# A change to a kernel

A Trainium2 kernel in raw Bass. Each change is traced through the code before it is run; then its result is given, and at the end why.

## The inputs

From the reference program:

~~~python
D_MODEL = 1024
BATCH = 1
SEQ = 512
DEPTH = 2
HEAD_DIM = 64
N_HEADS = D_MODEL // HEAD_DIM
N_KV_HEADS = 4
GRID_W = 64
NA_ROWS_MAX = 8
NA_COLS = 16
WINDOW = 128
BLOCK = 128
N_BUCKETS = 32
MAX_EXACT = 8
MAX_DISTANCE = 128
D_FF = 4 * D_MODEL
N_MIXERS = 2
N_A_LAYERS = (DEPTH + 1) // 2
N_B_LAYERS = DEPTH // 2
EPS = 1e-6
kernel_name = "hybrid_natten_swa_sqrelu_encoder"
_drawn_inputs = setup_inputs
def setup_inputs(seed: int = 0) -> dict:
    key = jax.random.key(seed)
    ks = jax.random.split(key, 14)
    f32 = jnp.float32
    D = D_MODEL
    kvd = N_KV_HEADS * HEAD_DIM
    res_scale = (2 * DEPTH) ** -0.5
    return {
        "x": jax.random.normal(ks[0], (BATCH, SEQ, D), f32),
        "mix_norm": 1.0 + 0.01 * jax.random.normal(ks[1], (DEPTH, D), f32),
        "mlp_norm": 1.0 + 0.01 * jax.random.normal(ks[2], (DEPTH, D), f32),
        "final_norm": 1.0 + 0.01 * jax.random.normal(ks[3], (D,), f32),
        "na_w_qkv": jax.random.normal(ks[4], (N_A_LAYERS, D, 3 * D), f32) * D ** -0.5,
        "na_rpb": 0.1 * jax.random.normal(ks[5], (N_A_LAYERS, N_HEADS, 2 * NA_ROWS_MAX - 1, 2 * NA_COLS - 1), f32),
        "na_w_o": jax.random.normal(ks[6], (N_A_LAYERS, D, D), f32) * D ** -0.5 * res_scale,
        "swa_w_qkv": jax.random.normal(ks[7], (N_B_LAYERS, D, D + 2 * kvd), f32) * D ** -0.5,
        "swa_sinks": 0.5 * jax.random.normal(ks[8], (N_B_LAYERS, N_HEADS), f32),
        "swa_w_o": jax.random.normal(ks[9], (N_B_LAYERS, D, D), f32) * D ** -0.5 * res_scale,
        "t5_rel_table": 0.1 * jax.random.normal(ks[10], (N_BUCKETS, N_HEADS), f32),
        "mlp_w_in": jax.random.normal(ks[11], (DEPTH, D, D_FF), f32) * D ** -0.5,
        "mlp_w_out": jax.random.normal(ks[12], (DEPTH, D_FF, D), f32) * D_FF ** -0.5 * res_scale,
    }
def setup_inputs(seed=0):
    import zlib
    import numpy as np
    out = dict(_drawn_inputs(seed))
    spreads = {}
    factors = {'mix_norm': 8.0,
     'mlp_norm': 6.749,
     'final_norm': 36.432,
     'na_rpb': 7.66,
     'swa_sinks': 8.0,
     't5_rel_table': 33.43}
    for name, (base, spread) in spreads.items():
        noise = np.random.default_rng([zlib.crc32(name.encode()), seed]).standard_normal(out[name].shape)
        drawn = base * np.exp(spread * noise) if base else spread * noise
        out[name] = __import__('jax').numpy.asarray(drawn.astype(out[name].dtype))
    for name, factor in factors.items():
        out[name] = (out[name] * factor).astype(out[name].dtype)
    return out
~~~

## The kernel

This version passes the check below. Parts that the changes do not touch are left out, as marked.

~~~python
import numpy as np
from contextlib import ExitStack
import concourse.bass as bass
from concourse import mybir
F32 = mybir.dt.float32
F32R = mybir.dt.float32r
ALU = mybir.AluOpType
ACT = mybir.ActivationFunctionType
P = 128
D, SEQ, FF = 1024, 512, 4096
HD, HEADS, KV = 64, 16, 4
ROWS, COLS = 8, 64
NA_COLS = 16
KT = D // P
PAIRS = HEADS // 2
QT = SEQ // P
BLOCKS = 8
CHUNK = BLOCKS * P
HALF = FF // 2 // P
EPS = 1e-6
LOWEST = -3.0e38
QC = COLS // QT
# ... lines 23 to 26 left out
RPB_R, RPB_C = 2 * ROWS - 1, 2 * NA_COLS - 1
PITCH = 64
BIAS_RUN = (ROWS - 1) * PITCH + BIASC
SW_FIRST = [0, 4, 1, 2, 3, 5]
SW_BLOCKS = [(0, 2), (0, 3), (1, 3), (2, 2)]
# ... lines 32 to 34 left out
UNIT = 6 * P
CH_NA, CH_NAO, CH_MLP0 = 0, 24, 32
CH_SW, CH_SWO, CH_MLP1 = 96, 108, 116
CHUNKS = 180
GR_NA, GR_NAO, GR_MLP0, GR_SW, GR_SWO, GR_MLP1 = 0, 24, 32, 80, 92, 100
# ... lines 40 to 45 left out
NA_EARLY = [(0, 8), (8, 14), (14, 20)]
SPLIT_AFTER = {0: 5, 2: 6, 4: 7, 6: 8, 7: 9}
UNITS_NA = 2 * PAIRS
TI_NA, TI_MLP0, TI_SW, TI_MLP1 = 0, 16, 48, 58
NORMS = 5
class At:
    def __init__(self, a, b=0, i=None):
        self.a, self.b, self.i = a, b, i
    def __add__(self, n):
        return At(self.a + n, self.b, self.i)
    def __mul__(self, n):
        return At(self.a * n, self.b * n, self.i)
    @property
    def v(self):
        return self.a if self.i is None or self.b == 0 else self.i * self.b + self.a
    @property
    def half(self):
        return At(self.a // 2, self.b // 2, self.i)
    @property
    def odd(self):
# ... lines 66 to 71 stand in the diff
            return ctx.enter_context(nc.sbuf_tensor(name, shape, dt))
        def sem(name):
            return ctx.enter_context(nc.semaphore(name))
# ... lines 75 to 78 left out
        u_hi, u_lo = sb("u_hi", [P, HALF, SEQ], F32R), sb("u_lo", [P, HALF, SEQ], F32R)
        k_hi, k_lo = sb("k_hi", [P, 2, SEQ], F32R), sb("k_lo", [P, 2, SEQ], F32R)
        v_parts = sb("v_parts", [P, 8, 2, 2, HD], F32R)
        v_quarters = v_parts[:].rearrange("p n h t d -> p n (h t) d")
        v_hi, v_lo = v_quarters[:, :, 0:4:3, :], v_quarters[:, :, 1:3, :]
        o_raw, o_tok = sb("o_raw", [P, 2, 2, HD]), sb("o_tok", [P, 2, 2, HD])
        pt_parts = sb("pt_parts", [P, 2, 8, P], F32R)
        pt_hi, pt_lo = pt_parts[:, 0, :, :], pt_parts[:, 1, :, :]
        bias = sb("bias_pairs", [P, 2, 2, ROWS * PITCH])
        probs = sb("probs", [P, 2 * UNIT])
        vT = sb("vT", [P, SEQ])
# ... lines 90 to 97 left out
        ident, ones = sb("ident", [P, P]), sb("ones", [P, P])
# ... lines 99 to 103 left out
        nmax, rsum = sb("nmax", [P, 2, QT]), sb("rsum", [P, 2, QT])
        esink, rden = sb("esink", [P, 2, QT]), sb("rden", [P, 2, 2, 2, 1])
# ... lines 106 to 108 left out
        acc = [ctx.enter_context(nc.psum_tensor(f"acc{n}", [P, SEQ], F32)) for n in range(2)]
        s_ps = ctx.enter_context(nc.psum_tensor("s_ps", [P, 2, 512], F32))
        pt_ps = ctx.enter_context(nc.psum_tensor("pt_ps", [P, 8, P], F32))
        om_ps = ctx.enter_context(nc.psum_tensor("om_ps", [P, 2, QT, P], F32))
        o_ps, misc_ps = om_ps[:, 0, :, :], om_ps[:, 1, :, :]
# ... lines 114 to 117 left out
        na_bias_landed = [sem("na_bias_landed0"), sem("na_bias_landed1")]
        t5_bias_landed = [sem("t5_bias_landed0"), sem("t5_bias_landed1")]
        y_stored, sinks_placed, rpb_reversed = sem("y_stored"), sem("sinks_placed"), sem("rpb_reversed")
        filled, pool_filled, ident_made = sem("filled"), sem("pool_filled"), sem("ident_made")
        t5_product, t5_cleared, t5_made = sem("t5_product"), sem("t5_cleared"), sem("t5_made")
        nsink_made = sem("nsink_made")
        w_hi_made, w_split, w_used = sem("w_hi_made"), sem("w_split"), sem("w_used")
        acc_taken = sem("acc_taken")
        early_done = sem("early_done")
        squared, tile_hi, tile_split = sem("squared"), sem("tile_hi"), sem("tile_split")
        x_prepared, h_split, sq_cleared = sem("x_prepared"), sem("h_split"), sem("sq_cleared")
        keys_doubled = sem("keys_doubled")
        idle_made, h_low, first_hi = sem("idle_made"), sem("h_low"), sem("first_hi")
        first_rstd_done, first_rstd_made = sem("first_rstd_done"), sem("first_rstd_made")
        stat_done, std_made, rstd_made = sem("stat_done"), sem("std_made"), sem("rstd_made")
# ... lines 133 to 139 stand in the diff
        first_logits, first_queries_hi = sem("first_logits"), sem("first_queries_hi")
        o_hi_made, o_split = sem("o_hi_made"), sem("o_split")
        y_made = sem("y_made")
        last_rstd_done = sem("last_rstd_done")
        half_tokens = [slice(0, SEQ // 2), slice(SEQ // 2, SEQ)]
# ... lines 145 to 149 left out
        def f32(ap):
            return ap.bitcast(F32)
# ... lines 152 to 161 left out
        def flat(t):
            return t.rearrange("p a b -> p (a b)")
        def rpb_rows(heads, r):
            first = rpb_dram[heads, 1 + PITCH * r:]
# ... lines 166 to 171 left out
        TOP, BOTTOM = slice(0, HD), slice(HD, P)
        na_probs = probs[:, 0:QT * ROWS * WC].rearrange("p (j n) -> p j n", j=QT)
        HEAD_ROWS = (TOP, BOTTOM)
# ... lines 175 to 180 left out
        def sw_probs(n, hh):
            blocks = SW_BLOCKS[n][1]
            at = (n % 2) * UNIT + blocks * P * hh
            return probs[:, at:at + blocks * P]
        def first_square(k):
            return probs[:, SEQ * (k % 3):SEQ * (k % 3 + 1)]
        def half_tiles(t, g):
# ... lines 188 to 193 stand in the diff
            return misc_ps if g else o_ps
        def sw_unit(p, n):
            return p * 4 + (UNITS_NA + n)
        block = ctx.enter_context(nc.Block())
        @block.sync
        def _(sp):
            def load_weights(c, place=None):
# ... lines 201 to 206 stand in the diff
            sp.dma_start(rpb_in[:], rpb).then_inc(rpb_landed, 16)
            load_weights(At(1))
            for k in range(2, KT):
                sp.dma_start(x[:, k, :], xT[k]).then_inc(x_landed[k], 16)
            load_weights(At(2))
            load_weights(At(3))
            with sp.Fori(2, CH_SW // 2) as i:
                for n in range(2):
# ... lines 215 to 221 stand in the diff
                sp.wait_ge(y_made, k + 1)
                sp.dma_start(out[k][:, half_tokens[0]], x[:, k, half_tokens[0]]).then_inc(y_stored, 16)
            for k in range(0, KT, 2):
                sp.wait_ge(y_made, KT + k + 2)
                sp.dma_start(out[k:k + 2, :, half_tokens[1]].rearrange("k p t -> p k t"),
                             x[:, k:k + 2, half_tokens[1]]).then_inc(y_stored, 16)
            sp.wait_ge(y_stored, 16 * (KT + KT // 2))
        @block.gpsimd
        def _(pool):
            nc.gpsimd.memset(rpb_pad[:], 0.0).then_inc(pool_filled, 1)
            nc.gpsimd.memset(ident[:], 0.0).then_inc(pool_filled, 1)
# ... lines 233 to 237 left out
            first = PITCH - NA_COLS - RPB_C
# ... lines 239 to 248 left out
            def masked_bias(pair, g):
# ... lines 250 to 253 left out
                for i in range(4):
                    rows, j = bias_rows(pair.odd, i // 2), 2 * g + i % 2
# ... lines 256 to 259 left out
            def split_weights(c):
                pool.wait_ge(w_hi_made, c + 1)
                pool.wait_ge(w_split, c)
                nc.gpsimd.tensor_tensor(w_lo[:, c % 2, :], w_raw[:, c % 2, :], f32(w_hi[:, c % 2, :]),
                                        ALU.subtract).then_inc(w_split, 1)
            def load_t5_bias(pair):
                heads = bass.ds((pair * 2).v, 2)
                for a in range(P // QC):
                    at = P - QC - QC * a
# ... lines 269 to 317 left out
        def _(pe):
# ... lines 319 to 326 left out
            def part(c, g, tile, ks, k0=0, first=True, last=True, taken=False, bank=None, weights=None):
                hi, lo = weights or (w_hi[:, c.odd, :], w_lo[:, c.odd, :])
                bank = acc[g.odd][:] if bank is None else bank
# ... lines 330 to 340 left out
            def early_part(ch, gr, heads_before, start, stop):
                heads = 0
                for n in range(start, stop):
                    (g, k), c, b = EARLY_BLOCKS[n], n // BLOCKS, slice(n % BLOCKS * P, (n % BLOCKS + 1) * P)
                    if n % BLOCKS == 0:
                        pe.wait_ge(w_split, ch + c + 1)
                    if k == 0 and g < 2:
                        pe.wait_ge(acc_taken, gr + g - 1)
                    if k == 0 and g == 2:
                        pe.wait_ge(logits_made, UNITS_NA + (4 * PAIRS if heads_before else 0))
                    if 2 * (k + 1) > heads:
                        heads = 2 * (k + 1)
                        pe.wait_ge(o_split, heads_before + heads)
                    bank = acc[g][:] if g < 2 else s_ps[:, g - 2, :]
                    odd = (ch + c) % 2
                    ins = product(bank, (w_hi[:, odd, b], w_lo[:, odd, b]), u_tile(k), k == 0, k == KT - 1)
                    if n % BLOCKS == BLOCKS - 1:
                        ins.then_inc(w_used, 1)
                    elif k == KT - 1:
                        ins.then_inc(early_done, 1)
# ... lines 361 to 397 left out
            def head_products(dst, queries, keys):
                parts = (((u_hi, k_hi), True, False), ((u_hi, k_lo), False, False), ((u_lo, k_hi), False, True))
# ... lines 400 to 414 left out
            def na_transpose(p, g):
                unit = p * 2 + g
                pe.wait_ge(probs_made, (unit + 1).v)
                if unit.a >= 1:
                    pe.wait_ge(pt_split, unit.v)
                for j in range(QT):
                    for b in range(2):
# ... lines 422 to 445 stand in the diff
                unit = p * 2 + g
                pe.wait_ge(pt_split, (unit + 1).v)
                pe.wait_ge(v_split, (p * 2 + 2).v)
# ... lines 449 to 456 left out
                ins.then_inc(pv_done, 1)
# ... lines 458 to 466 left out
            def na_step(m, dense=True):
                p, c, g = m + -1, m * 3 + CH_NA, m * 3 + GR_NA
                def dense_part(n, first=0, last=KT):
                    if dense:
                        part(c + n, g + n, h_tile, ALL[first:last])
                    else:
                        start, stop = NA_EARLY[n]
                        early_part(CH_NAO, GR_NAO, 0, start + first, min(start + last, stop))
# ... lines 475 to 481 left out
                na_scores(p, 1)
                dense_part(1)
                na_values(p, 0)
# ... lines 485 to 495 stand in the diff
                                     stop=True).then_inc(t5_product, 1)
                early_part(ch, gr, heads_before, LAST_OUT, len(EARLY_BLOCKS))
                for n in range(2):
                    pe.wait_ge(acc_taken, gr + n + 1)
                    part(At(ch + EARLY + n), At(gr + EARLY + n), u_tile, ALL, taken=True)
                for n in range(2, 4):
                    part(At(ch + EARLY + n), At(gr + EARLY + n), u_tile, ALL)
            def last_group(split):
                pe.wait_ge(tile_split, split + HALF)
                for n, t in enumerate(half_tokens):
                    pe.wait_ge(acc_taken, LAST_G + n - 1)
                    bank = acc[1 - n][:, t]
                    for c in range(2):
                        if n == 0:
                            pe.wait_ge(w_split, CHUNKS - 1 + c)
# ... lines 511 to 565 left out
            def sw_scores(p, n):
                if n == 0:
                    first = p.a == 0 and p.b == 0
                    pe.wait_ge(tile_split, TI_SW + 2 if first else (p + (TI_SW + 3)).v)
                    pe.wait_ge(keys_doubled, 2 if first else 4)
                pe.wait_ge(logits_made, sw_unit(p, n).v)
                kb, nb = SW_BLOCKS[n]
                for hh in range(2):
                    queries, keys = q_stack(p.odd, hh)[:, P * n:P * (n + 1)], slice(P * kb, P * (kb + nb))
                    nc.tensor.matmul(s_ps[:, hh, 0:nb * P], queries, k_stack_hi(p.odd, hh)[:, keys], start=True, stop=False)
                    ins = nc.tensor.matmul(s_ps[:, hh, 0:nb * P], queries, k_stack_lo(p.odd, hh)[:, keys], start=False,
                                           stop=True)
                ins.then_inc(scores_done, 1)
            def sw_transpose(p, n):
# ... lines 580 to 600 stand in the diff
                    pe.wait_ge(v_split, UNITS_NA + 1)
                transpose_v([vT[:, b * P:(b + 1) * P] for b in range(QT)])
            def sw_step(m, before=True, last=None):
                p, c, g = m + -1, m + (CH_SW + 4), m + (GR_SW + 4)
                def dense_part(n):
                    if last == 8:
                        early_part(CH_SWO, GR_SWO, HEADS, n + 4, n + 5)
                    elif n < 4:
                        part(c, g, h_tile, [4 + n])
                    elif last == 7:
                        early_part(CH_SWO, GR_SWO, HEADS, n - 4, n - 3)
                    else:
                        part(c + 1, g + 1, h_tile, [n - 4])
# ... lines 614 to 629 stand in the diff
            pe.wait_ge(ident_made, 1)
            first_groups()
            na_step(At(1))
            with pe.Fori(0, 3) as i:
# ... lines 634 to 640 stand in the diff
            part(At(CH_SW + 2), At(GR_SW + 2), h_tile, ALL)
            part(At(CH_SW + 3), At(GR_SW + 3), h_tile, range(4))
            sw_v_blocks(0)
            part(At(CH_SW + 3), At(GR_SW + 3), h_tile, range(4, 8))
# ... lines 645 to 649 left out
            pe.wait_ge(v_split, UNITS_NA + 2)
            sw_step(At(1), before=False)
            with pe.Fori(0, 2) as i:
                for n in range(2):
                    sw_step(At(2 + n, 2, i))
            sw_step(At(6))
# ... lines 656 to 666 stand in the diff
            def split_weights(c):
                if c.a >= 2:
                    act.wait_ge(w_used, (c + -1).v)
                act.wait_ge(w_landed[c.odd], ((c.half + 1) * 16).v)
                nc.scalar.copy(w_hi[:, c.odd, :], w_raw[:, c.odd, :]).then_inc(w_hi_made, 1)
# ... lines 672 to 681 left out
            def gain_of(n, k):
                at = k + KT * n
# ... lines 684 to 704 left out
            def tile_high(g, e, dst, square=None, order=None):
# ... lines 706 to 710 left out
                if order is not None:
                    dst, src = order[0](dst), order[1](src)
                nc.scalar.copy(dst, src).then_inc(tile_hi, 1)
            def queries_high(m):
                first = m.a == 0 and m.b == 0
                act.wait_ge(acc_taken, GR_SW + 2 if first else (m + (GR_SW + 5)).v)
                src = scaled[:, 1 if first else m.odd, :]
                nc.scalar.copy(q_stack(m.odd, 0)[TOP, :], src[TOP, :]).then_inc(first_queries_hi, 1)
                nc.scalar.copy(q_stack(m.odd, 1)[BOTTOM, :], src[BOTTOM, :]).then_inc(tile_hi, 1)
# ... lines 720 to 726 left out
            def v_high(batch, dst):
                act.wait_ge(vt_done, (batch + 1).v)
                nc.scalar.copy(dst, misc_ps[:].rearrange("p n (h d) -> p n h d", h=2)).then_inc(v_hi_made, 1)
# ... lines 730 to 732 left out
            def pt_high(unit, blocks):
                act.wait_ge(pt_done, (unit + 1).v)
                nc.scalar.copy(pt_hi[:, 0:blocks, :], pt_ps[:, 0:blocks, :]).then_inc(pt_hi_made, 1)
# ... lines 736 to 787 left out
            def output_projection(ch, gr, norm):
                split_weights(At(ch + EARLY))
                for k in range(KT):
                    prepare_x(norm, At(k), lambda: act.wait_ge(acc_taken, gr + k + 1))
                    if k in SPLIT_AFTER:
                        split_weights(At(ch + SPLIT_AFTER[k]))
                load_sqrt()
# ... lines 795 to 841 left out
            def sw_exp(p, n, hh):
# ... lines 843 to 845 left out
                else:
                    act.wait_ge(logits_made, (sw_unit(p, n) + 1).v)
# ... lines 848 to 850 left out
            def sw_sinks(p, g):
                if g == 0:
                    act.wait_ge(sinks_placed, (p + 1).v)
                for hh in range(2):
                    s = slice(2 * hh, 2 * hh + 2)
# ... lines 856 to 882 stand in the diff
            split_weights(At(0))
            act.wait_ge(gain_landed, 16)
            for k in range(KT):
# ... lines 886 to 902 left out
            deviation(2)
            split_weights(At(CH_SW + 2))
            keys_high(0)
# ... lines 906 to 916 stand in the diff
                    sw_step(At(2 + n, 2, i))
            sw_step(At(8), dense=False)
            sw_pt_high(At(7), 3)
            sw_o_high(At(7), 0)
# ... lines 921 to 925 left out
        def _(dve):
            def split_weights(c):
                dve.wait_ge(w_hi_made, (c + 1).v)
                nc.vector.tensor_tensor(w_lo[:, c.odd, :], w_raw[:, c.odd, :], f32(w_hi[:, c.odd, :]),
                                        ALU.subtract).then_inc(w_split, 1)
            def clear_squares(n):
                nc.vector.memset(sqsum[:], 0.0).then_inc(sq_cleared, 1)
            def finish_x(n, k):
# ... lines 934 to 942 left out
                nc.vector.tensor_tensor(sqsum[:], sqsum[:], probs[:, SEQ * k.odd:SEQ * (k.odd + 1)],
                                        ALU.add).then_inc(h_split, 1)
            def reciprocal_deviation(n):
                dve.wait_ge(std_made, n + 1)
                nc.vector.reciprocal(rstd[:], rstd[:]).then_inc(rstd_made, 1)
                dve.wait_ge(rstd_made, n + 1)
            def scale(c, g, dst, factor, op=ALU.mult, order=lambda t: t, bank=None):
                bank = acc[g.odd][:] if bank is None else bank
                dve.wait_ge(w_used, (c + 1).v)
                nc.vector.scalar_tensor_tensor(out=dst, in0=order(bank), scalar=factor,
                                               in1=order(rstd[:]), op0=op, op1=ALU.mult).then_inc(acc_taken, 1)
            def scale_tile(c, g, e, factor, op=ALU.mult):
                if e.a >= 2:
                    dve.wait_ge(tile_split, (e + -1).v)
                scale(c, g, scaled[:, e.odd, :], factor, op)
            def tile_low(e, dst, hi, order=(lambda t: t, lambda t: t)):
# ... lines 959 to 982 stand in the diff
                nc.vector.reciprocal(dens_of(rden, g), rsum[:, g, :]).then_inc(den_made, 1)
            def na_o_sum(p, g):
                unit = p * 2 + g
                dve.wait_ge(pv_done, (unit + 1).v)
                dve.wait_ge(o_shifted, (unit + 1).v)
                if unit.a >= 1:
                    dve.wait_ge(o_split, unit.v)
                nc.vector.tensor_tensor(o_t[TOP, :, :], om_ps[TOP, :, 0, :], o_far[TOP, :, :], ALU.add)
                nc.vector.tensor_tensor(o_t[BOTTOM, :, :], om_ps[BOTTOM, :, 3, :], o_far[BOTTOM, :, :],
                                        ALU.add).then_inc(o_added, 1)
                dve.wait_ge(o_added, (unit + 1).v)
                nc.vector.tensor_tensor(o_t[TOP, :, :], om_ps[TOP, :, 1, :], o_t[TOP, :, :], ALU.add)
                nc.vector.tensor_tensor(o_t[BOTTOM, :, :], om_ps[BOTTOM, :, 2, :], o_t[BOTTOM, :, :],
                                        ALU.add).then_inc(o_summed, 1)
# ... lines 997 to 1028 left out
            def first_tiles():
# ... lines 1030 to 1032 left out
                nc.vector.reciprocal(first_std[:], first_std[:]).then_inc(rstd_made, 1)
# ... lines 1034 to 1040 left out
            def na_step(m, dense=True, before=True):
                p, c, g = m + -1, m * 3 + CH_NA, m * 3 + GR_NA
                na_logits(p, 0)
                if not before:
                    split_weights(c + 1)
                else:
                    na_o_sum(p + -1, 1)
# ... lines 1048 to 1060 stand in the diff
                    tile_low(e, u_lo[:, 8 + m.odd, :], u_hi[:, 8 + m.odd, :], (in_tiles, by_tile))
                    e = m * 2 + (TI_NA + 1)
                    scale_tile(c + 1, g + 1, e, 1.0)
                    split_weights(c + 3)
# ... lines 1065 to 1076 left out
            def add_early(ch, done_before, k):
# ... lines 1078 to 1081 left out
                bank = acc[k][:] if k < 2 else s_ps[:, k - 2, :]
                nc.vector.tensor_tensor(x[:, k, :], bank, x[:, k, :], ALU.add).then_inc(acc_taken, 1)
            def output_projection(ch, gr, norm):
                def add(k):
                    if k < EARLY:
                        add_early(ch, 0 if norm == 1 else EARLY - 1, k)
                    else:
                        add_to_x(At(ch + k), At(gr + k), At(k))
                split_weights(At(ch + EARLY))
                add(0)
                for k in range(KT):
                    if k < EARLY - 1:
                        add(k + 1)
                    elif k >= EARLY:
                        add(k)
                    finish_x(norm, At(k))
                    if k in SPLIT_AFTER:
                        split_weights(At(ch + SPLIT_AFTER[k]))
            def last_norm():
                def add(n):
# ... lines 1102 to 1105 left out
                def reciprocal(n):
                    dve.wait_ge(std_made, NORMS + n)
                    nc.vector.reciprocal(last_std[:, n, :], last_std[:, n, :]).then_inc(rstd_made, 1)
                    dve.wait_ge(last_rstd_done, n + 1)
# ... lines 1110 to 1164 left out
            def sw_logits(p, n):
                unit = sw_unit(p, n)
                dve.wait_ge(scores_done, (unit + 1).v)
                if n == 0:
                    dve.wait_ge(t5_bias_landed[p.odd], ((p.half + 1) * (16 * P // QC)).v)
                    dve.wait_ge(sinks_placed, (p + 1).v)
                dve.wait_ge(pt_done, (unit + -1).v)
                dve.sem_inc(logits_begun, 1)
                kb, nb = SW_BLOCKS[n]
                at = (kb - n + 1) * P
                for hh in range(2):
                    ins = logits(sw_probs(n, hh), s_ps[:, hh, 0:nb * P], bias[:, p.odd, hh, at:at + nb * P], sw_nsink[:, p.odd, hh:hh + 1],
                                 n // 2, 2 * hh + n % 2)
# ... lines 1178 to 1199 stand in the diff
                scale_tile(m + (CH_SW + 4), m + (GR_SW + 4), m + (TI_SW + 2), HD ** -0.5)
            def queries_low(m):
                first = m.a == 0 and m.b == 0
                src = scaled[:, 1 if first else m.odd, :]
                for hh in range(2):
                    if hh == 0:
                        dve.wait_ge(first_queries_hi, (m + 1).v)
                    else:
                        dve.wait_ge(tile_hi, TI_SW + 2 if first else (m + (TI_SW + 3)).v)
                    own, other = HEAD_ROWS[hh], HEAD_ROWS[1 - hh]
                    ins = nc.vector.tensor_tensor(q_stack(m.odd, hh)[other, :], src[own, :],
                                                  f32(q_stack(m.odd, hh)[own, :]), ALU.subtract)
                ins.then_inc(tile_split, 1)
            def keys_low(kv):
                dve.wait_ge(tile_hi, TI_SW + 2 * kv + 1)
                for hh in range(2):
                    own = HEAD_ROWS[hh]
                    ins = nc.vector.tensor_tensor(k_stack_lo(kv, hh)[own, :], scaled[own, 0, :],
                                                  f32(k_stack_hi(kv, hh)[own, :]), ALU.subtract)
                ins.then_inc(tile_split, 1)
# ... lines 1220 to 1243 stand in the diff
            nc.vector.memset(eps[:], EPS).then_inc(filled, 1)
            dve.wait_ge(filled, 1)
            nc.vector.tensor_copy(idle_a[:], ones[:]).then_inc(idle_made, 1)
            nc.vector.tensor_copy(idle_b[:].rearrange("p (a b) -> p a b", a=QT),
                                  ones[:, None, :].to_broadcast([P, QT, P])).then_inc(idle_made, 1)
# ... lines 1249 to 1270 left out
            nc.vector.tensor_scalar(nsink[:], sink[:], -1.0, None, ALU.mult).then_inc(nsink_made, 1)
# ... lines 1272 to 1274 left out
            nc.vector.tensor_copy(t5_row[:, P - 1:P - 1 + RELS], flat(misc_ps[:])[0:HEADS, 0:RELS]).then_inc(t5_made, 1)
# ... lines 1276 to 1282 left out
            scale_first_queries()
            split_weights(At(CH_SW + 3))
            queries_low(At(0))
# ... lines 1286 to 1308 stand in the diff
            mlp(CH_MLP1, GR_MLP1, TI_MLP1, 3)
def blocks_of(w):
    k, m = w.shape
    t = w.reshape(k // P, P, m // P, P).transpose(2, 0, 1, 3).reshape(-1, BLOCKS, P, P)
# ... lines 1313 to 1339 left out
def kernel(x, mix_norm, mlp_norm, final_norm, na_w_qkv, na_rpb, na_w_o, swa_w_qkv, swa_sinks, swa_w_o,
# ... lines 1341 to 1348 left out
    sw_k, sw_v = sw[:, D:D + KV * HD], sw[:, D + KV * HD:]
    sw_kv = np.concatenate([sw_k[:, :P], sw_v[:, :P], sw_k[:, P:], sw_v[:, P:]], axis=1)
    sw_o = arr(swa_w_o)[0].reshape(HEADS, HD, D)[heads].reshape(D, D)
# ... lines 1352 to 1380 left out
~~~

## The check

Each version is built for the chip and then run in the instruction-level simulator with its race detector on. The run must end, and the outputs must be finite and agree with the reference within bounds. A version can fail by a data race, a semaphore race, a deadlock, NaN or inf, wrong values, a read of memory that it has not written, or a refusal by the build. The simulator fills memory that was never written with NaN and refuses most reads of bytes that still belong to an earlier tile.

## Change 1, to the kernel above

~~~diff
--- before.py
+++ after.py
@@ -66,6 +66,7 @@
         return self.a % 2
 def encoder(nc, xT, wstream, gains, rpb, sinks, rel_table, na_mask, onehot, out):
     t5_dram = nc.dram_tensor("t5_shifted", (QC, HEADS, T5_W), F32, kind="Internal").ap()
+    rden_dram = nc.dram_tensor("inverse_sums", (2, QT, P), F32, kind="Internal").ap()
     rpb_dram = nc.dram_tensor("rpb_reversed", (HEADS, RPB_R * PITCH), F32, kind="Internal").ap()
     with ExitStack() as ctx:
         def sb(name, shape, dt=F32):
@@ -133,7 +134,8 @@
         bias_made, logits_begun = sem("bias_made"), sem("logits_begun")
         scores_done, logits_made, probs_made = sem("scores_done"), sem("logits_made"), sem("probs_made")
         pt_done, pt_hi_made, pt_split, pv_done = sem("pt_done"), sem("pt_hi_made"), sem("pt_split"), sem("pv_done")
-        o_added, o_summed, ot_done, esink_made = sem("o_added"), sem("o_summed"), sem("ot_done"), sem("esink_made")
+        o_added, o_summed, esink_made = sem("o_added"), sem("o_summed"), sem("esink_made")
+        rden_stored, rden_landed = sem("rden_stored"), sem("rden_landed")
         vt_done, v_hi_made, v_split = sem("vt_done"), sem("v_hi_made"), sem("v_split")
         den_made, exp_made, na_first_logits = sem("den_made"), sem("exp_made"), sem("na_first_logits")
         o_shifted = sem("o_shifted")
@@ -188,6 +190,17 @@
             return by_tile(t)[:, 2 * g:2 * g + 2, :, :]
         def half_blocks(t, hh):
             return t[:, 256 * hh:256 * (hh + 1)]
+        sw_v = v_parts[:].rearrange("p n h t d -> p n (h t d)").rearrange("p n (t h d) -> p n t h d", t=2, h=2)
+        sw_v_hi, sw_v_lo = sw_v[:, :, 0, :, :], sw_v[:, :, 1, :, :]
+        sw_pt = u_lo[:, 10:16, :].rearrange("p a b -> p (a b)").rearrange("p (t b h u q) -> p t b h u q", t=2, b=3, h=2, u=2)
+        sw_rden = vT[:].rearrange("p (g n) -> p g n", g=2)
+        sw_o = o_tok[:].rearrange("p h j d -> p (h j d)")
+        def dens_of(t, g):
+            return t[:, g, :, :, :].rearrange("p a b c -> p (a b c)")
+        def sw_pt_part(t, n):
+            first, blocks = SW_BLOCKS[n]
+            first -= n // 2
+            return sw_pt[:, t, first:first + blocks, :, n % 2, :].rearrange("p b h q -> p (b h) q")
         def sw_unit_by(p, n, by):
             return p + (n + by) // 4, (n + by) % 4
         def sw_bank(g):
@@ -201,6 +214,20 @@
                 if c.a >= 2 or c.b:
                     sp.wait_ge(w_split, (c + -1).v)
                 sp.dma_start(w_raw[:, c.odd, :], wstream[c.v if place is None else place]).then_inc(w_landed[c.odd], 16)
+            def turn_inverse(p, g):
+                sp.wait_ge(den_made, (p * 4 + (HEADS + 2 * g + 2)).v)
+                if p.a >= 1:
+                    sp.wait_ge(o_summed, (p * 2 + (HEADS - 1 + g)).v)
+                sp.dma_start(rden_dram[g].rearrange("t q -> q t"), dens_of(rden, g), allow_slow_non_contiguous=True).then_inc(rden_stored, 16)
+                sp.wait_ge(rden_stored, (p * 32 + 16 * (g + 1)).v)
+                for hh in range(2):
+                    sp.dma_start(sw_rden[HEAD_ROWS[hh], g, :], rden_dram[g, 2 * hh:2 * hh + 2, :].rearrange("t q -> (t q)").partition_broadcast(HD)
+                                 ).then_inc(rden_landed, 16)
+            def sw_step(m, before=True):
+                if before:
+                    turn_inverse(m + -2, 1)
+                load_weights(m + (CH_SW + 7))
+                turn_inverse(m + -1, 0)
             load_weights(At(0))
             for k in range(2):
                 sp.dma_start(x[:, k, :], xT[k]).then_inc(x_landed[k], 16)
@@ -215,7 +242,12 @@
                     load_weights(At(n, 2, i))
             for n, place in enumerate(SW_FIRST):
                 load_weights(At(CH_SW + n), CH_SW + place)
-            with sp.Fori((CH_SW + len(SW_FIRST)) // 2, CHUNKS // 2) as i:
+            for n in range(6, 8):
+                load_weights(At(CH_SW + n))
+            for m in range(1, PAIRS + 1):
+                sw_step(At(m), before=m > 1)
+            turn_inverse(At(7), 1)
+            with sp.Fori((CH_SWO + 4) // 2, CHUNKS // 2) as i:
                 for n in range(2):
                     load_weights(At(n, 2, i))
             for k in range(KT):
@@ -422,24 +454,6 @@
                         ins = nc.tensor.transpose(pt_ps[:, 2 * j + b, :], na_probs[:, j, b * P:(b + 1) * P],
                                                   ident[:])
                 ins.then_inc(pt_done, 1)
-            def values(dst, tiles, v_blocks, hh):
-                last = len(tiles) - 1
-                for b, (t, n) in enumerate(zip(tiles, v_blocks)):
-                    def low():
-                        nc.tensor.matmul(dst[:, HD * hh:HD * (hh + 1)], pt_lo[:, t, :], v_hi[:, n, hh, :], start=False,
-                                         stop=False)
-                    if b:
-                        low()
-                    ins = nc.tensor.matmul(dst, pt_hi[:, t, :], v_parts[:, n, hh, :, :].rearrange("p a b -> p (a b)"),
-                                           start=b == 0, stop=b == last)
-                    if not b:
-                        low()
-                return ins
-            def transpose_o(done, bank):
-                pe.wait_ge(o_summed, (done + 1).v)
-                for jj in range(2):
-                    ins = nc.tensor.transpose(bank[:, jj, :], o_tok[:, jj, :, :].rearrange("p a b -> p (a b)"), ident[:])
-                ins.then_inc(ot_done, 1)
             def outputs_read(units):
                 pe.wait_ge(o_summed, units.v)
             def na_values(p, g):
@@ -485,11 +499,9 @@
                 na_transpose(p, 1)
                 dense_part(2)
                 na_values(p, 1)
-            def output_projection(ch, gr, heads_before, start, bank):
+            def output_projection(ch, gr, heads_before, start, with_table):
                 early_part(ch, gr, heads_before, start, LAST_OUT)
-                if bank is not None:
-                    transpose_o(At(heads_before + HEADS - 1), bank)
-                else:
+                if with_table:
                     pe.wait_ge(table_landed, 16 * 2)
                     outputs_read(At(UNITS_NA))
                     nc.tensor.matmul(flat(misc_ps[:])[0:HEADS, 0:RELS], table[:], onehot_sb[:], start=True,
@@ -580,21 +592,25 @@
                 unit = sw_unit(p, n)
                 pe.wait_ge(probs_made, (unit + 1).v)
                 pe.wait_ge(pt_split, unit.v)
-                at = 0
-                for hh in range(2):
-                    for b in range(SW_BLOCKS[n][1]):
-                        ins = nc.tensor.transpose(pt_ps[:, at, :], sw_probs(n, hh)[:, b * P:(b + 1) * P], ident[:])
-                        at += 1
+                for b in range(SW_BLOCKS[n][1]):
+                    for hh in range(2):
+                        ins = nc.tensor.transpose(pt_ps[:, 2 * b + hh, :], sw_probs(n, hh)[:, b * P:(b + 1) * P], ident[:])
                 ins.then_inc(pt_done, 1)
-            def sw_values(p, n):
-                kb, nb = SW_BLOCKS[n]
-                pe.wait_ge(pt_split, (sw_unit(p, n) + 1).v)
-                if n % 2 == 0:
-                    pe.wait_ge(o_split, (p * 2 + (HEADS - 1 + n // 2)).v)
-                for hh in range(2):
-                    ins = values(sw_bank(n // 2)[:, 2 * hh + n % 2, :], range(nb * hh, nb * hh + nb),
-                                 range(4 * p.odd + kb, 4 * p.odd + kb + nb), hh)
-                ins.then_inc(pv_done, 1)
+            def sw_values(p, g):
+                pe.wait_ge(pt_split, (sw_unit(p, 2 * g + 1) + 1).v)
+                pe.wait_ge(o_summed, (p * 2 + (HEADS - 1 + g)).v)
+                dst = flat(sw_bank(g)).rearrange("p (h u q) -> p h u q", h=2, u=2)
+                def products(b, units, start=False, stop=False):
+                    block = 4 * p.odd + g + b
+                    stationary = [t[:, block, :, :].rearrange("p h d -> p (h d)") for t in (sw_v_hi, sw_v_lo)]
+                    for n, (v, t) in enumerate(((0, 0), (0, 1), (1, 0))):
+                        ins = nc.tensor.matmul(dst[:, :, units, :], stationary[v], sw_pt[:, t, b, :, units, :],
+                                               start=start and n == 0, stop=stop and n == 2)
+                    return ins
+                both, only = ((0, 1), 2) if g == 0 else ((1, 2), 0)
+                products(both[0], slice(0, 2), start=True)
+                products(only, slice(1 - g, 2 - g))
+                products(both[1], slice(0, 2), stop=True).then_inc(pv_done, 2)
             def sw_v_blocks(kv):
                 pe.wait_ge(acc_taken, GR_SW + 2 * kv + 3)
                 if kv:
@@ -614,16 +630,14 @@
                 for n in range(4):
                     if before or n >= 1:
                         sw_transpose(*sw_unit_by(p, n, -1))
-                    if n == 0 and before:
-                        transpose_o(p * 2 + (HEADS - 2), sw_bank(0))
-                    if n == 2 and before:
-                        transpose_o(p * 2 + (HEADS - 1), sw_bank(1))
                     dense_part(2 * n)
-                    dense_part(2 * n + 1)
                     if n < 3 or last != 8:
                         sw_scores(*sw_unit_by(p, n, 1))
-                    if before or n >= 1:
-                        sw_values(*sw_unit_by(p, n, -1))
+                    dense_part(2 * n + 1)
+                    if n == 0 and before:
+                        sw_values(p + -1, 1)
+                    if n == 2:
+                        sw_values(p, 0)
             pe.wait_ge(idle_made, 2)
             keep_busy(12)
             pe.wait_ge(filled, 1)
@@ -634,7 +648,7 @@
                 for n in range(2):
                     na_step(At(2 + n, 2, i))
             na_step(At(8), dense=False)
-            output_projection(CH_NAO, GR_NAO, 0, NA_EARLY[-1][1], None)
+            output_projection(CH_NAO, GR_NAO, 0, NA_EARLY[-1][1], True)
             mlp(CH_MLP0, GR_MLP0, TI_MLP0, 1)
             part_after_norm(At(CH_SW), At(GR_SW), 2)
             part(At(CH_SW + 1), At(GR_SW + 1), h_tile, ALL)
@@ -656,11 +670,9 @@
             sw_step(At(7), last=7)
             sw_step(At(8), last=8)
             sw_transpose(At(7), 3)
-            early_part(CH_SWO, GR_SWO, HEADS, 12, 14)
-            transpose_o(At(2 * HEADS - 2), sw_bank(0))
-            early_part(CH_SWO, GR_SWO, HEADS, 14, 16)
-            sw_values(At(7), 3)
-            output_projection(CH_SWO, GR_SWO, HEADS, 2 * BLOCKS, sw_bank(1))
+            early_part(CH_SWO, GR_SWO, HEADS, 12, 16)
+            sw_values(At(7), 1)
+            output_projection(CH_SWO, GR_SWO, HEADS, 2 * BLOCKS, False)
             mlp(CH_MLP1, GR_MLP1, TI_MLP1, 3)
         @block.scalar
         def _(act):
@@ -856,27 +868,29 @@
                     ins = nc.scalar.activation(esink[:, g, s], nmax[:, g, s], ACT.Exp, bias=sw_sink[:, p.odd, hh:hh + 1])
                 ins.then_inc(esink_made, 1)
             def sw_pt_high(p, n):
-                pt_high(sw_unit(p, n), 2 * SW_BLOCKS[n][1])
+                act.wait_ge(pt_done, (sw_unit(p, n) + 1).v)
+                nc.scalar.copy(sw_pt_part(0, n), pt_ps[:, 0:2 * SW_BLOCKS[n][1], :]).then_inc(pt_hi_made, 1)
             def sw_o_high(p, g):
-                act.wait_ge(ot_done, (p * 2 + (g + 1)).v)
-                nc.scalar.copy(half_blocks(u_hi[:, p.v, :], g), flat(sw_bank(g)[:, 0:2, :])).then_inc(o_hi_made, 1)
+                act.wait_ge(o_summed, (p * 2 + (HEADS + g + 1)).v)
+                nc.scalar.copy(half_blocks(u_hi[:, p.v, :], g), sw_o).then_inc(o_hi_made, 1)
             def sw_step(m, before=True, dense=True):
                 p = m + -1
                 for n in range(4):
                     if before or n >= 1:
                         sw_pt_high(*sw_unit_by(p, n, -1))
+                    if n == 0 and before:
+                        sw_o_high(p + -1, 0)
+                    if n == 2 and dense:
+                        queries_high(m)
                     sw_exp(p, n, 0)
                     sw_exp(p, n, 1)
-                    if n % 2 == 1:
-                        sw_sinks(p, n // 2)
-                    if n == 0 and before:
-                        sw_o_high(p + -1, 0)
+                    if n == 1:
+                        sw_sinks(p, 0)
                     if n == 2 and before:
                         sw_o_high(p + -1, 1)
-                    if n == 2 and dense:
-                        queries_high(m)
                     if n == 3:
                         split_weights(m + (CH_SW + 6))
+                        sw_sinks(p, 1)
             act.dma_start(gain[:], gains).then_inc(gain_landed, 16)
             act.wait_ge(filled, 2)
             load_sqrt()
@@ -906,11 +920,11 @@
             split_weights(At(CH_SW + 3))
             queries_high(At(0))
             split_weights(At(CH_SW + 4))
-            v_high(At(UNITS_NA), v_hi[:, 0:4, :, :])
+            v_high(At(UNITS_NA), sw_v_hi[:, 0:4, :, :])
             split_weights(At(CH_SW + 5))
             keys_high(1)
             split_weights(At(CH_SW + 6))
-            v_high(At(UNITS_NA + 1), v_hi[:, 4:8, :, :])
+            v_high(At(UNITS_NA + 1), sw_v_hi[:, 4:8, :, :])
             sw_step(At(1), before=False)
             with act.Fori(0, 3) as i:
                 for n in range(2):
@@ -959,24 +973,14 @@
                 dve.wait_ge(tile_hi, (e + 1).v)
                 nc.vector.tensor_tensor(order[0](dst), order[1](scaled[:, e.odd, :]), order[0](f32(hi)),
                                         ALU.subtract).then_inc(tile_split, 1)
-            def v_low(batch, s):
+            def v_low(batch, hi, lo):
                 dve.wait_ge(v_hi_made, (batch + 1).v)
-                nc.vector.tensor_tensor(v_lo[:, s, :, :], misc_ps[:].rearrange("p n (h d) -> p n h d", h=2),
-                                        f32(v_hi[:, s, :, :]), ALU.subtract).then_inc(v_split, 1)
+                nc.vector.tensor_tensor(lo, misc_ps[:].rearrange("p n (h d) -> p n h d", h=2), f32(hi),
+                                        ALU.subtract).then_inc(v_split, 1)
             def pt_low(unit, blocks):
                 dve.wait_ge(pt_hi_made, (unit + 1).v)
                 nc.vector.tensor_tensor(pt_lo[:, 0:blocks, :], pt_ps[:, 0:blocks, :], f32(pt_hi[:, 0:blocks, :]),
                                         ALU.subtract).then_inc(pt_split, 1)
-            def o_sum(done, unit, g, bank, dens):
-                dve.wait_ge(pv_done, (unit + 1).v)
-                parts = bank[:].rearrange("p i (t d) -> p i d t", t=2)
-                dens(g)
-                nc.vector.tensor_reduce(o_raw[:].rearrange("p h j d -> p (h j) d"), parts, mybir.AxisListType.X, ALU.add).then_inc(o_added, 1)
-                dve.wait_ge(o_added, (done + 1).v)
-                nc.vector.tensor_tensor(o_tok[:].rearrange("p j h d -> p h j d"), o_raw[:],
-                                        rden[:, g, :, :, :].to_broadcast([P, 2, 2, HD]), ALU.mult).then_inc(o_summed, 1)
-            def dens_of(t, g):
-                return t[:, g, :, :, :].rearrange("p a b c -> p (a b c)")
             def na_inverse(p, g):
                 unit = p * 2 + g
                 dve.wait_ge(exp_made, (unit + 1).v)
@@ -1048,13 +1052,13 @@
                 na_inverse(p, 0)
                 if before:
                     na_o_low(p + -1, 1)
-                v_low(p * 2, slice(0, 4))
+                v_low(p * 2, v_hi[:, 0:4, :, :], v_lo[:, 0:4, :, :])
                 if dense:
                     e = m * 2 + TI_NA
                     scale_tile(c, g, e, HD ** -0.5)
                 na_logits(p, 1)
                 pt_low(p * 2, 8)
-                v_low(p * 2 + 1, slice(4, 8))
+                v_low(p * 2 + 1, v_hi[:, 4:8, :, :], v_lo[:, 4:8, :, :])
                 na_inverse(p, 1)
                 if dense:
                     split_weights(c + 2)
@@ -1178,22 +1182,28 @@
                     if hh == 0:
                         ins.then_inc(first_logits, 1)
                 ins.then_inc(logits_made, 1)
-            def sw_o_sum(p, g):
-                done = p * 2 + (HEADS + g)
-                def dens(g):
-                    dve.wait_ge(esink_made, (p * 2 + (g + 1)).v)
-                    nc.vector.tensor_tensor(dens_of(rden, g), rsum[:, g, :], esink[:, g, :], ALU.add).then_inc(den_made, 1)
-                    made = p * 4 + (HEADS + 2 * g)
-                    dve.wait_ge(den_made, (made + 1).v)
-                    nc.vector.reciprocal(dens_of(rden, g), dens_of(rden, g)).then_inc(den_made, 1)
-                    dve.wait_ge(den_made, (made + 2).v)
-                o_sum(done, sw_unit(p, 2 * g + 1), g, sw_bank(g), dens)
+            def sw_inverse(p, g):
+                made = p * 4 + (HEADS + 2 * g)
+                dve.wait_ge(esink_made, (p * 2 + (g + 1)).v)
+                nc.vector.tensor_tensor(dens_of(rden, g), rsum[:, g, :], esink[:, g, :], ALU.add).then_inc(den_made, 1)
+                dve.wait_ge(den_made, (made + 1).v)
+                nc.vector.reciprocal(dens_of(rden, g), dens_of(rden, g)).then_inc(den_made, 1)
             def sw_pt_low(p, n):
-                pt_low(sw_unit(p, n), 2 * SW_BLOCKS[n][1])
+                dve.wait_ge(pt_hi_made, (sw_unit(p, n) + 1).v)
+                nc.vector.tensor_tensor(sw_pt_part(1, n), pt_ps[:, 0:2 * SW_BLOCKS[n][1], :], f32(sw_pt_part(0, n)),
+                                        ALU.subtract).then_inc(pt_split, 1)
+            def sw_normalise(p, g):
+                dve.wait_ge(pv_done, (sw_unit(p, 2 * g + 1) + 1).v)
+                dve.wait_ge(rden_landed, (p * 64 + 32 * (g + 1)).v)
+                bank = flat(sw_bank(g)).rearrange("p (h n) -> p h n", h=2)
+                for hh in range(2):
+                    rows = HEAD_ROWS[hh]
+                    ins = nc.vector.tensor_tensor(sw_o[rows, :], bank[rows, hh, :], sw_rden[rows, g, :], ALU.mult)
+                ins.then_inc(o_summed, 1)
             def sw_o_low(p, g):
                 dve.wait_ge(o_hi_made, (p * 2 + (HEADS + g + 1)).v)
-                nc.vector.tensor_tensor(half_blocks(u_lo[:, p.v, :], g), flat(sw_bank(g)[:, 0:2, :]),
-                                        half_blocks(f32(u_hi[:, p.v, :]), g), ALU.subtract).then_inc(o_split, 1)
+                nc.vector.tensor_tensor(half_blocks(u_lo[:, p.v, :], g), sw_o, half_blocks(f32(u_hi[:, p.v, :]), g),
+                                        ALU.subtract).then_inc(o_split, 1)
             def scale_first_queries():
                 scale_tile(At(CH_SW + 1), At(GR_SW + 1), At(TI_SW + 1), HD ** -0.5)
             def scale_queries(m):
@@ -1220,24 +1230,28 @@
             def sw_step(m, before=True, dense=True):
                 p = m + -1
                 for n in range(4):
+                    if n == 0 and before:
+                        sw_normalise(p + -1, 0)
                     if before or n >= 1:
                         sw_pt_low(*sw_unit_by(p, n, -1))
+                    if n < 3 or dense:
+                        sw_logits(*sw_unit_by(p, n, 1))
+                    if n == 0 and before:
+                        sw_inverse(p + -1, 1)
                     if n == 0:
                         split_weights(m + (CH_SW + 5))
-                    if n == 1 and before:
-                        sw_o_sum(p + -1, 1)
-                    if n == 3:
-                        sw_o_sum(p, 0)
-                    if n < 3 or dense:
-                        sw_logits(*sw_unit_by(p, n, 1))
                     if n == 0 and before:
                         sw_o_low(p + -1, 0)
                     if n == 1 and dense:
                         scale_queries(m)
+                    if n == 1:
+                        sw_inverse(p, 0)
+                    if n == 2 and before:
+                        sw_normalise(p + -1, 1)
+                    if n == 2 and dense:
+                        queries_low(m)
                     if n == 2 and before:
                         sw_o_low(p + -1, 1)
-                    if n == 2 and dense:
-                        queries_low(m)
                     if n == 3 and not dense:
                         split_weights(m + (CH_SW + 6))
             nc.vector.memset(ones[:], 1.0).then_inc(filled, 1)
@@ -1286,23 +1300,25 @@
             dve.wait_ge(t5_stored, 16 * QC)
             scale(At(CH_SW + 2), At(GR_SW + 2), vT[:, :], 1.0)
             split_weights(At(CH_SW + 4))
-            v_low(At(UNITS_NA), slice(0, 4))
+            v_low(At(UNITS_NA), sw_v_hi[:, 0:4, :, :], sw_v_lo[:, 0:4, :, :])
             scale_tile(At(CH_SW + 3), At(GR_SW + 3), At(TI_SW + 2), 1.0)
             split_weights(At(CH_SW + 5))
             keys_low(1)
             dve.wait_ge(vt_done, UNITS_NA + 1)
             scale(At(CH_SW + 4), At(GR_SW + 4), vT[:, :], 1.0)
             sw_logits(At(0), 0)
-            v_low(At(UNITS_NA + 1), slice(4, 8))
+            v_low(At(UNITS_NA + 1), sw_v_hi[:, 4:8, :, :], sw_v_lo[:, 4:8, :, :])
             sw_step(At(1), before=False)
             with dve.Fori(0, 3) as i:
                 for n in range(2):
                     sw_step(At(2 + n, 2, i))
             sw_step(At(8), dense=False)
             sw_pt_low(At(7), 3)
+            sw_inverse(At(7), 1)
+            sw_normalise(At(7), 0)
+            split_weights(At(CH_SWO + 3))
             sw_o_low(At(7), 0)
-            split_weights(At(CH_SWO + 3))
-            sw_o_sum(At(7), 1)
+            sw_normalise(At(7), 1)
             clear_squares(3)
             sw_o_low(At(7), 1)
             output_projection(CH_SWO, GR_SWO, 3)
~~~

### Trace

1. The hunks in order:
   - DRAM `rden_dram` (2, QT, P) is added.
   - `ot_done` goes; `rden_stored` and `rden_landed` come.
   - New views: `sw_v` on `v_parts`, `sw_pt` on `u_lo[10:16]`, `sw_rden` on `vT`, `sw_o` on `o_tok`.
   - SP gains `turn_inverse` and `sw_step`; its weight loads for the window layer are unrolled.
   - PE loses `values` and `transpose_o`. Transposes are reordered, and `sw_values(p, g)` now yields the output already transposed, into `sw_bank(g)`.
   - `output_projection` takes a flag. The PE step and tail are reordered.
   - ACT: `sw_pt_high`, `sw_o_high` and the step order change.
   - DVE: `v_low` takes views; `sw_inverse` and `sw_normalise` replace `sw_o_sum`; `sw_o_low` now reads `sw_o`; step and tail are reordered.

2. Layout of P-transposes. Units n = 0..3 have `SW_BLOCKS` (0,2), (0,3), (1,3), (2,2). After `first -= n // 2`, the slots are 0-1, 0-2, 0-2, 1-2, with u = n % 2. For g=0 the products take blocks 0 and 1 for both units, and block 2 with `slice(1, 2)`, which is n=1 only. For g=1 they take 1 and 2 for both, and 0 with `slice(0, 1)`, which is n=2. The V block is `4 * p.odd + g + b`, matching kb. The first matmul covers all 512 columns with `start`, one bank exactly. The shapes agree.

3. Do g=0 and g=1 overwrite each other in `sw_pt`? ACT's `sw_pt_high(p, 2)` waits for `pt_done` of unit (p,2), transposed by PE in n=3, after `sw_values(p, 0)` in n=2. Likewise (p+1,0) is transposed in n=1, after `sw_values(p, 1)` in n=0. The Trainium skill (TensorE: Matmul & The Clock Gate) says matmuls start and complete in program order, so the reads are over.

4. `pv_done`: 16 from the first layer, then `then_inc(pv_done, 2)` per g. The wait `sw_unit(p, 2g+1) + 1` is 18 for (0,0), 20 for (0,1), 48 for (7,1). The counts match. Bank reuse waits for `o_summed >= 2p + 15 + g`, which is the count after (p-1, g). That closes.

5. `vT` as `sw_rden`: the first write follows `den_made >= 18`, from `sw_inverse(0,0)`. DVE passes `v_low(UNITS_NA+1)` first, which waited through `v_hi_made` for the last transposes reading `vT`. Ordered.

6. Statistics: `sw_inverse(p,1)` runs at n=0 of step p+2. `rsum[:,1]` is rewritten only by the exponentials of (p+1,2) and (p+1,3), whose logits DVE makes in n=1 and n=2. `nmax` and `esink` have the same order. `sw_o` is rewritten by `sw_normalise(p,1)` only after `sw_o_low(p,0)`, which waited for ACT's `o_hi_made`. No overlap there.

7. Can SP stall? In step m it needs `inverse(m-2,1)`, from DVE step m, n=0. It then loads chunk m+103 after `w_split >= m+102`, from DVE's split in the same n=0. Then it needs `inverse(m-1,0)`, from n=1. DVE's n=0 needs the normaliser of (m-2,0), which SP sent in step m-1; n=2 needs (m-2,1), sent at the start of step m. Step 1 loads 104, step 8 loads 111, and the loop resumes at 112. No cycle appears.

8. `rden_stored`: each turn issues one store and waits for `32p + 16(g+1)` before continuing: 16, 32, 48. One store is outstanding at a time, so this counter is unambiguous.

9. `rden_landed`: each turn issues two loads with +16 each and SP does not wait for them. DVE waits for `p * 64 + 32 * (g + 1)`. Can the next turn's loads be in flight before DVE has passed the wait? First trip, turn (0,0) to turn (0,1): the latter needs `den_made >= 20`, from `sw_inverse(0,1)` in step 2, n=0. This follows `sw_normalise(0,0)`, which waited for 32. Ordered for this pair.

10. Next pair, turn (0,1) to turn (1,0). The first brings the counter from 32 to 64, read by `sw_normalise(0,1)` in step 2 at n=2. SP then does a weight load and turn (1,0), with these waits: `den_made >= 22`, given by `sw_inverse(1,0)` in step 2 at n=1; `o_summed >= 17`, given by `sw_normalise(0,0)` at n=0; and `rden_stored >= 48`. None is on `rden_landed` itself. DVE issues `if n == 1: sw_inverse(p, 0)` before `if n == 2 and before: sw_normalise(p + -1, 1)`. So no wait on `rden_landed` for the loads of (0,1) stands before the two loads of turn (1,0). Whether the wait for 64 can be met by a mixture, leaving part of `sw_rden[:, 1, :]` old, depends on what else orders the two turns' loads.

11. Does the common issuing queue or the intervening store wait order them? The Trainium skill (DMA: Bandwidth & Descriptors) says completion is not FIFO per issuing engine, and that two DMAs in flight sharing one semaphore can let a wait pass before the earlier has landed. The `rden_stored` wait counts the store's increments; whether it also covers the loads issued before the store is left open here. No other line closes it.

12. Middle trip, m=5: turn (3,1) targets 256, turn (4,0) targets 288. Turn (4,0) needs `den_made >= 34` and `o_summed >= 23`, the count after (3,0), so the same question stands. At the tail another pair raises it: DVE issues `sw_inverse(At(7), 1)` before `sw_normalise(At(7), 0)`, so turn (7,1)'s loads do not wait for DVE to pass 480 from turn (7,0). Every step from m=2 on raises the same question.

13. DRAM reuse: turn (p+1,g) stores into `rden_dram[g]` after `o_summed` for (p,g), which would follow the landing if the landed wait were sound. Any defect here would therefore start at `rden_landed`, not at a missing wait.

14. Weighing: indices, bank reuse, counts and SP's order hold. The omitted lines cannot add an order, since SP's turns and DVE's steps are printed in full. If the counter is ambiguous, that is structural on every run, though stale data needs unlucky timing. The forecast is a semaphore race on `rden_landed`, first at `sw_normalise(0, 1)`. The same defect might instead be named a data race on `sw_rden`.

Verdict before the run: it fails with a semaphore race (chance of passing: 17 in 100).

### Result

The version failed with a data race.

~~~text
RaceCondition: Single-core race (core 0)
WRITE(o_tok) without proper synchronization with prior op READ(o_tok) which is DVE instruction #617, but this WRITE is only synchronized with DVE instructions through #616.
Prior Instruction I-5927 : DVE TensorTensor out=[dt.float32r@u_lo_set:R[DVE_tmp_5934][[8192, 128], [1, 256]]] in=[dt.float32@o_tok_set:[[256, 128], [1, 256]], dt.float32@u_hi_set:R[DVE_tmp_5932][[8192, 128], [1, 256]]] op=AluOpType.subtract  update:S[o_split]++1
Current Instruction I-5953 : DVE TensorTensor wait:S[rden_landed]>=R[DVE_tmp_5950] out=[dt.float32@o_tok_set:[[256, 64], [1, 256]]] in=[dt.float32@om_ps_set:[[1024, 64], [1, 256]], dt.float32@vT_set:[[512, 64], [1, 256]]] op=AluOpType.mult 
~~~

## Trying a fix

Two Vector instructions meet in `o_tok`. #617 (I-5927) is `sw_o_low`, reading `sw_o`; I-5953, waiting on `rden_landed`, is `sw_normalise`, which overwrites it. The pair is likely `sw_o_low(p + -1, 1)` at n=2 and `sw_normalise(p + -1, 0)` opening the next step. Between them, `sw_logits` learns through `tile_split` and `scores_done` only of `queries_low`, just before the read: hence #616. Step 6 relied on `o_hi_made`, which covers ACT's read only. The change made `sw_o_low` read `o_tok` instead of PSUM. A repair must supply completion of the previous `sw_o_low`: `o_split` at 16 + 2p + g. Inside `sw_normalise` this covers every pair, tail included. Separately, step 10's doubt about the `rden_landed` count is closed by SP waiting for each turn's loads.

~~~diff
--- before.py
+++ after.py
@@ -224,4 +224,5 @@
                     sp.dma_start(sw_rden[HEAD_ROWS[hh], g, :], rden_dram[g, 2 * hh:2 * hh + 2, :].rearrange("t q -> (t q)").partition_broadcast(HD)
                                  ).then_inc(rden_landed, 16)
+                sp.wait_ge(rden_landed, (p * 64 + 32 * (g + 1)).v)
             def sw_step(m, before=True):
                 if before:
@@ -1195,4 +1196,5 @@
             def sw_normalise(p, g):
                 dve.wait_ge(pv_done, (sw_unit(p, 2 * g + 1) + 1).v)
+                dve.wait_ge(o_split, (p * 2 + (HEADS + g)).v)
                 dve.wait_ge(rden_landed, (p * 64 + 32 * (g + 1)).v)
                 bank = flat(sw_bank(g)).rearrange("p (h n) -> p h n", h=2)
~~~

The first layer leaves `o_split` at 16, and each `sw_o_low` adds one, so 16 + 2p + g names exactly the previous read, already issued by DVE; no cycle forms. SP's added wait counts 32 per turn, up to 512, and depends only on its own loads, so the next turn posts after the counted increments. The remaining risk is a further fault in the new PE layout or unseen lines, hidden because the run stopped early in the window layer. Chance of passing: 70 in 100.

The patched version passed the check.

The run confirms that with both waits the check passes, but not what the `rden_landed` wait contributes; the patched version was not run on a chip. The `o_split` wait cures the fault, and the change stays whole. SP's wait, placed after the loads, also holds the next weight load behind them, giving up that overlap.

## Why change 1 failed

The message asks that a later write be ordered after an earlier read, even on one engine. Before the change PE read `o_tok`, in `transpose_o`, ahead of the `sw_values` whose `pv_done` released the next write. On a chip the skill calls Vector's queue strict FIFO; its measured staleness is read-after-write, gone after one intervening operation. In the reported pair `sw_pt_low` and `sw_logits` lie between, so probably only the checker objects there.

The trace in hindsight. Step 6 went wrong: "`sw_o` is rewritten by `sw_normalise(p,1)` only after `sw_o_low(p,0)`, which waited for ACT's `o_hi_made`. No overlap there." Completion of Vector's own read was assumed from program order, and the next rewrite, (p,1) to (p+1,0), was not visited. Inside the steps the pair that it names is ordered all the same, because `sw_inverse(p, 0)` at n=1 waits on `den_made` for its own addition, which comes after that `sw_o_low`. In the tail nothing of the kind lies between `sw_o_low(At(7), 0)` and `sw_normalise(At(7), 1)`.

Steps 9 to 12 recount correctly: 64 for (0,1), 256 and 288 in the middle, 480 for (7,0). A mixed `rden_landed` count was not what the check reported. The patched version removes the doubt about it: SP waits for each turn's loads before it goes on. Step 13 holds for the reuse of `rden_dram`, but its "not at a missing wait" does not hold for the change: a missing wait on `o_split` was what the check found. Step 14 was wrong to rank the count as the failure to come, and its alternative, a data race on `sw_rden`, names the wrong buffer.

To carry over. When a change makes one engine both read and later rewrite a single-buffered tile, check that a wait reaches the reader's own increment, or that of a later compute instruction on the same engine, or that an explicit drain stands between them, for every successive pair including the one across loop steps and those in the tail. A wait that covers only another engine's read does not cover it.
